# A change to a kernel

A Trainium2 kernel in raw Bass. Each change is traced through the code before it is run; then its result is given, and at the end why.

## The inputs

From the reference program:

~~~python
D_MODEL = 1024
BATCH = 1
SEQ = 1024
DEPTH = 2
GRID_W = 64
CTX_LEN = 256
HEAD_DIM = 64
A_HEADS = 8
A_KV_HEADS = 2
WINDOW = 128
A_BLOCK = 128
A_WIDTH = A_HEADS * HEAD_DIM
A_KV_WIDTH = A_KV_HEADS * HEAD_DIM
A_IN = A_WIDTH + 2 * A_KV_WIDTH
B_GROUPS = 8
B_WIDTH = 512
B_GROUP_DIM = B_WIDTH // B_GROUPS
CHUNK = 128
AB_IN = A_IN + 2 * B_WIDTH
AB_OUT = A_WIDTH + B_WIDTH
C_HEADS = 16
C_WIDTH = C_HEADS * HEAD_DIM
NA_ROWS = 8
NA_COLS = 16
NA_COL_BLOCK = 16
NA_KEY_COLS = 32
RPB_R = 2 * NA_ROWS - 1
RPB_C = 2 * NA_COLS - 1
D_FF = 4 * D_MODEL
ROPE_BASE = 10000.0
LN_EPS = 1e-5
NEG_INF = -1e30
DEEPNORM_ALPHA = (2 * DEPTH) ** 0.25
DEEPNORM_BETA = (8 * DEPTH) ** -0.25
N_EVEN = (DEPTH + 1) // 2
N_ODD = DEPTH // 2
kernel_name = 'hybrid_window_gmlp_natten_prefix_dit'
_drawn_inputs = setup_inputs
def setup_inputs(seed: int = 0) -> dict:
    key = jax.random.key(seed)
    ks = jax.random.split(key, 24)
    f32 = jnp.float32
    def nrm(k, shape, scale):
        return jax.random.normal(k, shape, f32) * scale
    return {
        'x': nrm(ks[0], (BATCH, SEQ, D_MODEL), 1.0),
        'c': nrm(ks[1], (BATCH, D_MODEL), 1.0),
        'ctx': nrm(ks[2], (BATCH, CTX_LEN, D_MODEL), 1.0),
        'c_ctx': nrm(ks[3], (D_MODEL,), 1.0),
        'w_mod': nrm(ks[4], (DEPTH, D_MODEL, 6 * D_MODEL), 0.5 * D_MODEL ** -0.5),
        'b_mod': nrm(ks[5], (DEPTH, 6 * D_MODEL), 0.02),
        'ab_w_in': nrm(ks[6], (N_EVEN, D_MODEL, AB_IN), D_MODEL ** -0.5),
        'a_sink': nrm(ks[7], (N_EVEN, A_HEADS), 1.0),
        'b_ln_g': 1.0 + nrm(ks[8], (N_EVEN, B_WIDTH), 0.02),
        'b_ln_b': nrm(ks[9], (N_EVEN, B_WIDTH), 0.02),
        'b_ws': nrm(ks[10], (N_EVEN, B_GROUPS, CHUNK, CHUNK), CHUNK ** -0.5),
        'b_bs': 1.0 + nrm(ks[11], (N_EVEN, B_GROUPS, CHUNK), 0.02),
        'ab_w_out': nrm(ks[12], (N_EVEN, AB_OUT, D_MODEL), DEEPNORM_BETA * AB_OUT ** -0.5),
        'c_w_in': nrm(ks[13], (N_ODD, D_MODEL, 3 * C_WIDTH), D_MODEL ** -0.5),
        'c_rpb': nrm(ks[14], (N_ODD, C_HEADS, RPB_R, RPB_C), 0.1),
        'c_w_out': nrm(ks[15], (N_ODD, C_WIDTH, D_MODEL), DEEPNORM_BETA * C_WIDTH ** -0.5),
        'ln1_g': 1.0 + nrm(ks[16], (DEPTH, D_MODEL), 0.02),
        'ln1_b': nrm(ks[17], (DEPTH, D_MODEL), 0.02),
        'mlp_w1': nrm(ks[18], (DEPTH, D_MODEL, D_FF), D_MODEL ** -0.5),
        'mlp_w2': nrm(ks[19], (DEPTH, D_FF, D_MODEL), DEEPNORM_BETA * D_FF ** -0.5),
        'ln2_g': 1.0 + nrm(ks[20], (DEPTH, D_MODEL), 0.02),
        'ln2_b': nrm(ks[21], (DEPTH, D_MODEL), 0.02),
    }
def setup_inputs(seed=0):
    import zlib
    import numpy as np
    out = dict(_drawn_inputs(seed))
    spreads = {}
    factors = {'ctx': 5.439,
     'b_mod': 3.33,
     'a_sink': 64.0,
     'b_ln_g': 61.98,
     'b_ln_b': 61.028,
     'b_bs': 62.104,
     'c_rpb': 64.0}
    for name, (base, spread) in spreads.items():
        noise = np.random.default_rng([zlib.crc32(name.encode()), seed]).standard_normal(out[name].shape)
        drawn = base * np.exp(spread * noise) if base else spread * noise
        out[name] = jnp.asarray(drawn.astype(out[name].dtype))
    for name, factor in factors.items():
        out[name] = (out[name] * factor).astype(out[name].dtype)
    return out
~~~

## The kernel

This version passes the check below. Parts that the changes do not touch are left out, as marked.

~~~python
import numpy as np
import concourse.bass as bass
from concourse import mybir
F32 = mybir.dt.float32
F32R = mybir.dt.float32r
ALU = mybir.AluOpType
ACT = mybir.ActivationFunctionType
AXX = mybir.AxisListType.X
P = 128
D = 1024
KT = D // P
SEQ, CTX = 1024, 256
TOK = SEQ + CTX
XT, CT = SEQ // P, CTX // P
DEPTH = 2
HD = 64
FF = 4 * D
FC = 256
NCH = FF // FC
# ... lines 20 to 26 left out
SH_A, SC_A, G_A, SH_M, SC_M, G_M = range(6)
# ... lines 28 to 68 left out
def stage_modulation(nc, io, k):
# ... lines 70 to 76 left out
    s_silu, s_tr, s_col, s_mm, s_add, s_turn, s_mod = [k.sem(f"mod_{x}") for x in ("silu", "tr", "col", "mm", "add", "turn", "mod")]
    s_part = [k.sem(f"mod_w{kt}") for kt in range(KT)]
    with nc.Block() as block:
        @block.sync
        def _(sp):
            sp.dma_start(crow[0:KT, :], io["c"].rearrange("a (k p) -> (a k) p", p=P)).then_inc(s_in, 16)
            sp.dma_start(crow[KT:2 * KT, :], io["c_ctx"].rearrange("(k p) -> k p", p=P)).then_inc(s_in, 16)
            for name, t in (("ident", k.ident), ("eps", k.eps)):
# ... lines 85 to 120 left out
        def _(dve):
# ... lines 122 to 126 left out
            dve.tensor_tensor(mrow[0:ROWS4, :], k.bank[1][0:ROWS4, :], brow[0:ROWS4, :], ALU.add).then_inc(s_add, 1)
            dve.wait_ge(s_turn, 1)
            for half in range(2):
                dst, src, plus = mod_columns(k, 0, half, k.bank[2])
                dve.tensor_scalar(dst, src, plus, None, ALU.add).then_inc(s_mod, 1)
# ... lines 132 to 136 left out
def mod_columns(k, batch, half, bank):
    layer, at = batch // 3, batch % 3 * 16 + 8 * half
    part = batch % 3 * 2 + half
    src = bank.rearrange("p (j q e) -> p q j e", q=QUAD, e=32)[:, 2 * half:2 * half + 2, :, 0:2]
# ... lines 141 to 144 left out
def stage_rows(nc, io, k, layer, kind):
    tag = f"r{layer}{kind}"
    sb = Place(nc, tag, k.after_ht)
    tiles = XT if (layer == DEPTH - 1 and kind) else XT + CT
# ... lines 149 to 153 left out
    if kind == 1:
        wh, wl = sb("wh", [P, KT, D], F32R), sb("wl", [P, KT, D], F32R)
        raw = sb("raw", [P, 2, D])
# ... lines 157 to 159 left out
    if kind < 2:
        xin = sb("xin", [P, xbuf, D])
    res = sb("res", [P, nbuf, D])
    modt = sb("modt", [P, mbuf, KT, P])
    if kind:
        lng, lnb = sb("lng", [P, D]), sb("lnb", [P, D])
    if kind == 2:
        rstd, nbias = sb("rstd", [P, 2, tiles]), sb("nbias", [P, tiles])
    if kind == 1:
        gate = sb("gate", [P, 2, D])
        stats, mv = sb("stats", [P, 2, 2, 6]), sb("mv", [P, 2, 2])
        rstd = sb("rstd", [P, 2, 2])
    if kind == 1:
        raww = nc.alloc_sbuf_tensor_at(f"{tag}_raww", [P, KT, D], F32, offset=shared)
        assert shared + KT * D * 4 <= sb.at
# ... lines 175 to 197 left out
    with nc.Block() as block:
        @block.sync
        def _(sp):
# ... lines 201 to 212 left out
            if kind:
                sp.dma_start(lng[:, :], bass.AP(tensor=io[f"ln{ln}_g"].tensor, offset=layer * D, ap=[[0, P], [1, D]])).then_inc(s_row, 16)
                sp.dma_start(lnb[:, :], bass.AP(tensor=io[f"ln{ln}_b"].tensor, offset=layer * D, ap=[[0, P], [1, D]])).then_inc(s_row, 16)
# ... lines 216 to 243 left out
        def _(pool):
            if kind:
                pool.wait_ge(s_row, 64 if kind == 1 else 32)
            for t in range(0, tiles, 2 if last else 1):
                if last:
                    pool.wait_ge(s_norm, t + 1)
                    pool.tensor_tensor(res[:, t % nbuf, :], res[:, t % nbuf, :], lng[:, :], ALU.mult).then_inc(s_g, 1)
                elif kind == 1:
                    r = res[:, t % nbuf, :]
                    pool.wait_ge(s_dve, C * t + 6)
                    pool.tensor_tensor(r, r, lng[:, :], ALU.mult).then_inc(s_g, 1)
                    pool.wait_ge(s_g, t + 1)
                    pool.tensor_tensor(r, r, lnb[:, :], ALU.add).then_inc(s_b, 1)
        @block.scalar
        def _(act):
# ... lines 259 to 263 left out
            def modulate(t):
# ... lines 265 to 267 left out
                for j in range(KT):
                    col = lambda part: k.mod[:, next_layer, part * KT + j, cond(t):cond(t) + 1]
                    a = act.activation(modt[:, t % mbuf, j, :], k.bank[4 + 2 * (t % 2) + j // 4][:, (j % 4) * P:(j % 4 + 1) * P], ACT.Identity,
                                       scale=col(msc), bias=col(msh))
# ... lines 272 to 283 left out
            if kind == 2:
                act.activation(rstd[:, 0, :], k.mv[:, 0:tiles, 1], ACT.Sqrt, bias=k.eps[:, 0:1]).then_inc(s_std, 1)
            for t in range(tiles):
                if kind == 1 and t + 1 < tiles:
                    high(t + 1)
                if last:
# ... lines 290 to 293 left out
                    act.activation(res[:, t % nbuf, :], y[:, t, :], ACT.Identity, scale=rstd[:, 1, t:t + 1],
                                   bias=nbias[:, t:t + 1]).then_inc(s_norm, 1)
                elif kind == 2:
                    modulate(t)
                elif kind == 1:
                    act.wait_ge(s_dve, C * t + 4)
                    act.activation(rstd[:, t % 2, 0:1], mv[:, t % 2, 1:2], ACT.Sqrt, bias=k.eps[:, 0:1]).then_inc(s_std, 1)
# ... lines 301 to 307 left out
        def _(dve):
            k.clear_last(dve)
            def low(t):
# ... lines 311 to 313 left out
                dve.tensor_tensor(catl[:, t % 2, :, :].rearrange("p j q -> p (j q)"), raw[:, t % 2, :],
                                  f32(cath[:, t % 2, :, :].rearrange("p j q -> p (j q)")), ALU.subtract).then_inc(s_low, 1)
            def split_ht(t):
# ... lines 317 to 320 left out
                for (lo, src_of), (hi, _) in zip(placed(k.htl, t), placed(k.hth, t)):
                    a = dve.tensor_tensor(lo, src_of(modt[:, t % mbuf, :, :]), f32(hi), ALU.subtract)
                a.then_inc(s_hl, 1)
            if kind == 1:
                low(0)
                for u in range(KT):
                    dve.wait_ge(s_whigh, u + 1)
                    dve.tensor_tensor(wl[:, u, :], raww[:, u, :], f32(wh[:, u, :]), ALU.subtract).then_inc(s_wlow, 1)
            if kind == 2:
# ... lines 330 to 333 left out
                if last:
                    dve.scalar_tensor_tensor(out=nbias[:, :], in0=k.mv[:, 0:tiles, 0], scalar=-1.0, in1=rstd[:, 1, :],
                                             op0=ALU.mult, op1=ALU.mult).then_inc(s_dve, 1)
                    for t in [t ^ 1 for t in range(tiles)]:
                        r = res[:, t % nbuf, :]
                        if t % 2:
                            dve.wait_ge(s_norm, t + 1)
                            dve.tensor_tensor(r, r, lng[:, :], ALU.mult).then_inc(s_odd, 1)
# ... lines 342 to 344 left out
                        dve.tensor_tensor(r, r, lnb[:, :], ALU.add).then_inc(s_b, 1)
                    return
                for t in range(tiles + 2):
                    if t < tiles:
# ... lines 349 to 352 left out
                        dve.scalar_tensor_tensor(out=r, in0=y[:, t, :], scalar=k.mv[:, t, 0:1], in1=lng[:, :],
                                                 op0=ALU.subtract, op1=ALU.mult).then_inc(s_dve, 1)
                        dve.wait_ge(s_dve, t + 2)
                        dve.scalar_tensor_tensor(out=r, in0=r, scalar=rstd[:, 1, t:t + 1], in1=lnb[:, :],
                                                 op0=ALU.mult, op1=ALU.add).then_inc(s_b, 1)
# ... lines 358 to 362 left out
            for t in range(tiles):
                if kind == 1 and t + 1 < tiles:
                    low(t + 1)
                if kind:
# ... lines 367 to 373 left out
                    for half in range(2):
                        i = dve.tensor_tensor(r[:, half * 512:half * 512 + 512], k.bank[b + half][:, :],
                                              g[:, half * 512:half * 512 + 512], ALU.mult)
# ... lines 377 to 379 left out
                    dve.scalar_tensor_tensor(out=r, in0=xin[:, t % xbuf, :], scalar=ALPHA, in1=r, op0=ALU.mult,
                                             op1=ALU.add).then_inc(s_dve, 1)
                    dve.wait_ge(s_dve, n + 2)
                    for half in range(2):
                        i = dve.bn_stats(stats[:, t % 2, half, :], r[:, half * 512:half * 512 + 512])
                    i.then_inc(s_dve, 1)
                    dve.wait_ge(s_dve, n + 3)
                    dve.bn_aggr(mv[:, t % 2, :], stats[:, t % 2, :, :].rearrange("p a b -> p (a b)")).then_inc(s_dve, 1)
# ... lines 388 to 392 left out
                    dve.tensor_scalar(r, r, mv[:, t % 2, 0:1], rstd[:, t % 2, 1:2], ALU.subtract, ALU.mult).then_inc(s_dve, 1)
# ... lines 394 to 399 left out
        def _(pe):
# ... lines 401 to 408 left out
            for t in range(tiles):
                if kind == 1:
                    if t >= 2:
                        pe.wait_ge(s_dve, C * (t - 2) + 1)
                    for kt in range(KT):
# ... lines 414 to 417 left out
                        for half in range(2):
                            n = slice(half * 512, half * 512 + 512)
                            o = k.bank[2 * (t % 2) + half][:, :]
# ... lines 421 to 432 left out
def stage_window(nc, io, k):
# ... lines 434 to 477 left out
    s_clear, s_brow, s_mm, s_add, s_turn, s_mod, s_gate = [sem(x) for x in ("clear", "brow", "mm", "add", "turn", "mod", "gate")]
# ... lines 479 to 482 left out
    SCORE_A, SCORE_B = k.pair[0], k.pair[1]
# ... lines 484 to 530 left out
    with nc.Block() as block:
# ... lines 532 to 649 left out
        def _(act):
# ... lines 651 to 669 left out
            def high(g):
# ... lines 671 to 682 left out
                else:
                    act.activation(qh[:, a:a + n], x, ACT.Copy, scale=HD ** -0.5).then_inc(s_hi, 1)
            def exps(n):
                keys = P * len(layout(unit(n)[1])[2]) + 1
                for hh in range(2):
                    act.wait_ge(s_max, 2 * n + hh + 1)
                    x, sm = sx[:, n % 2, hh, 0:keys], small[:, n % 2, hh, :]
                    act.activation(x, x, ACT.Exp, bias=sm[:, 0:1], scale=-1.0, accum_out=sm[:, 1:2]).then_inc(s_exp, 1)
# ... lines 691 to 743 left out
        def _(dve):
            k.clear_last(dve)
            def split(kind, it):
                dve.wait_ge(s_high[kind], it + 1)
                src, dst, h = raw[kind][:, :, :], wl[kind][:, :, :], f32(wh[kind][:, :, :])
                if kind == "v":
                    dve.tensor_tensor(dst, src, h, ALU.subtract).then_inc(s_low[kind], 1)
# ... lines 751 to 754 left out
                for e in range(2):
                    i = dve.tensor_tensor(dst[:, :, e, :], src[:, :, e, :], h[:, :, e, :], ALU.subtract)
                i.then_inc(s_low[kind], 1)
            def rotate(g):
# ... lines 759 to 765 left out
                dve.tensor_tensor(t1[:, 0:n], xq[:, 0:n], rc[:, a:a + n], ALU.mult).then_inc(s_rot, 1)
                for qd in range(4):
                    o, x = slice(32 * (qd ^ 1), 32 * (qd ^ 1) + 32), slice(32 * qd, 32 * qd + 32)
                    i = dve.tensor_tensor(t2[o, 0:n], xq[x, 0:n], rs[x, a:a + n], ALU.mult)
                i.then_inc(s_rot, 1)
                dve.wait_ge(s_rot, c + 2)
                dve.tensor_tensor(rot[:, 0:n], t1[:, 0:n], t2[:, 0:n], ALU.add).then_inc(s_rot, 1)
            def low(g):
# ... lines 774 to 780 left out
                if kind == "k":
                    dve.tensor_tensor(kl[:, a:a + n], x, f32(kh[:, a:a + n]), ALU.subtract).then_inc(s_lo, 1)
                else:
                    dve.scalar_tensor_tensor(out=ql[:, a:a + n], in0=x, scalar=HD ** -0.5, in1=f32(qh[:, a:a + n]),
                                             op0=ALU.mult, op1=ALU.subtract).then_inc(s_lo, 1)
# ... lines 786 to 789 left out
            def maxima(n):
# ... lines 791 to 798 left out
                for hh, two in enumerate((SCORE_A, SCORE_B)):
                    sm = small[:, n % 2, hh, :]
                    dve.tensor_tensor_reduce(sx[:, n % 2, hh, 0:keys], two[:, at:at + keys], table(hh, t), -1.0, 3.0e38,
                                             ALU.add, ALU.min, sm[:, 0:1]).then_inc(s_max, 1)
# ... lines 803 to 810 left out
            def normalise(n):
                keys = P * len(layout(unit(n)[1])[2])
                for hh in range(2):
# ... lines 814 to 817 left out
                    dve.tensor_scalar(x, x, sm[:, 2:3], None, ALU.mult).then_inc(s_p, 1)
            def mod_rows(b):
# ... lines 820 to 824 left out
                dve.tensor_tensor(mrow[0:ROWS4, :], BESIDE[0:ROWS4, :], brow[0:ROWS4, :], ALU.add).then_inc(s_add, 1)
            def mod_parts(b):
                dve.wait_ge(s_turn, b)
                for half in range(2):
                    dst, src, plus = mod_columns(k, b, half, BESIDE)
                    dve.tensor_scalar(dst, src, plus, None, ALU.add).then_inc(s_mod, 1)
# ... lines 831 to 844 left out
            for n in range(N + 1):
# ... lines 846 to 863 left out
                for u in gate_splits.get(n, ()):
                    dve.wait_ge(s_ghigh, u + 1)
                    dve.tensor_tensor(gwl[:, u % 4, :, :], graw[:, u % 2, :, :], f32(gwh[:, u % 4, :, :]), ALU.subtract).then_inc(s_glow, 1)
# ... lines 867 to 1010 left out
def stage_mix(nc, io, k):
    sb = Place(nc, "gate", k.after_ht)
    T = XT + CT
# ... lines 1014 to 1019 left out
    stats, mv, rstd = sb("stats", [P, 2, 6]), sb("mv", [P, T, 2]), sb("rstd", [P, 2, T])
# ... lines 1021 to 1027 left out
    with nc.Block() as block:
# ... lines 1029 to 1045 left out
        def _(act):
# ... lines 1047 to 1050 left out
            act.activation(rstd[:, 0, :], mv[:, :, 1], ACT.Sqrt, bias=k.eps[:, 0:1]).then_inc(s_std, 1)
# ... lines 1052 to 1060 left out
        def _(pool):
            pool.wait_ge(s_in, 64)
            for t in range(0, T, 2):
                x = vn[:, t, :]
                pool.wait_ge(s_dve, t // 2 * 3 + 2)
                pool.tensor_tensor(x, x, lng[:, :], ALU.mult).then_inc(s_ln, 1)
                pool.wait_ge(s_ln, t + 1)
                pool.tensor_tensor(x, x, lnb[:, :], ALU.add).then_inc(s_ln, 1)
        @block.vector
        def _(dve):
            k.clear_last(dve)
            for t in range(T):
                dve.wait_ge(s_gelu, t + 1)
                dve.bn_stats(stats[:, t % 2, :], gv[:, t, :]).then_inc(s_stat, 1)
                dve.wait_ge(s_stat, 2 * t + 1)
                dve.bn_aggr(mv[:, t, :], stats[:, t % 2, :]).then_inc(s_stat, 1)
                if t == 3:
                    dve.wait_ge(s_wst, 1)
                    for half in range(2):
                        dve.tensor_copy(wst[:, 4 * half:4 * half + 4, :], k.bank[4 + half][:, :].rearrange("p (g q) -> p g q", q=P)).then_inc(s_wsc, 1)
# ... lines 1081 to 1085 left out
            def combine(t):
# ... lines 1087 to 1091 left out
                for half in range(2):
                    dve.tensor_tensor(bo[:, t % 2, 256 * half:256 * (half + 1)].rearrange("p (g c) -> p g c", g=4),
                                      k.bank[2 * e + half][:, :].rearrange("p (g e c) -> p g e c", g=4, e=2)[:, :, t % 2, :],
                                      bst[:, 4 * half:4 * half + 4].unsqueeze(2).broadcast_to([P, 4, 64]), ALU.add).then_inc(s_bo, 1)
                dve.wait_ge(s_bo, B * t + 2)
                dve.wait_ge(s_gelu_u, t + 1)
                dve.tensor_tensor(bo[:, t % 2, :], bo[:, t % 2, :], uu[:, t, :], ALU.mult).then_inc(s_bo, 1)
            for t in range(0, T, 2):
                n = t // 2 * 3 + 1
                dve.tensor_scalar(vn[:, t, :], gv[:, t, :], mv[:, t, 0:1], rstd[:, 1, t:t + 1], ALU.subtract, ALU.mult).then_inc(s_dve, 1)
                dve.scalar_tensor_tensor(out=vn[:, t + 1, :], in0=gv[:, t + 1, :], scalar=mv[:, t + 1, 0:1], in1=lng[:, :],
                                         op0=ALU.subtract, op1=ALU.mult).then_inc(s_dve, 1)
                dve.wait_ge(s_dve, n + 2)
                dve.scalar_tensor_tensor(out=vn[:, t + 1, :], in0=vn[:, t + 1, :], scalar=rstd[:, 1, t + 1:t + 2], in1=lnb[:, :],
                                         op0=ALU.mult, op1=ALU.add).then_inc(s_dve, 1)
# ... lines 1107 to 1140 left out
def stage_attention(nc, io, k):
# ... lines 1142 to 1172 left out
    SCORE_A, SCORE_B = k.pair[0], k.pair[1]
# ... lines 1174 to 1213 left out
    with nc.Block() as block:
        @block.sync
        def _(sp):
            def weights(kind, it):
                if it:
                    sp.wait_ge(s_low[kind], it)
                col = "qkv".index(kind) * D + it * P
# ... lines 1221 to 1250 left out
        def _(pool):
# ... lines 1252 to 1256 left out
            for it in range(G):
# ... lines 1258 to 1261 left out
                for hh in range(2):
                    pool.tensor_tensor(tab[:, hh, W:W + 3 * P].rearrange("p (b r c) -> p b r c", b=3, c=BLK),
                                       skew[:, hh, :, 0:3 * BLK].rearrange("p r (b c) -> p b r c", b=3),
                                       rowm[:, :].rearrange("p (b r c) -> p b r c", b=3, c=BLK), ALU.add).then_inc(s_edge, 1)
# ... lines 1266 to 1268 left out
                for hh in range(2):
                    pool.tensor_tensor(tab[:, hh, 0:3 * P], tab[:, hh, W:W + 3 * P], colm[:, :], ALU.add).then_inc(s_mid, 1)
        @block.scalar
        def _(act):
# ... lines 1273 to 1277 left out
            def high(g):
# ... lines 1279 to 1285 left out
                else:
                    act.activation(qh[:, it % 2, a:a + n], x, ACT.Copy, scale=HD ** -0.5).then_inc(s_hi, 1)
            def exps(n):
                keys = P * len(layout(unit(n)[1])[2])
                for hh in range(2):
                    act.wait_ge(s_max, 2 * n + hh + 1)
                    x, sm = sx[:, n % 2, hh, 0:keys], small[:, n % 2, hh, :]
                    act.activation(x, x, ACT.Exp, bias=sm[:, 0:1], scale=-1.0, accum_out=sm[:, 1:2]).then_inc(s_exp, 1)
# ... lines 1294 to 1323 left out
        def _(dve):
            k.clear_last(dve)
            def split(kind, it):
                dve.wait_ge(s_high[kind], it + 1)
                dve.tensor_tensor(wl[kind][:, :, :], raw[kind][:, :, :], f32(wh[kind][:, :, :]), ALU.subtract).then_inc(s_low[kind], 1)
            def low(g):
# ... lines 1330 to 1334 left out
                if kind == "k":
                    dve.tensor_tensor(kl[:, it % KB, a:a + n], x, f32(kh[:, it % KB, a:a + n]), ALU.subtract).then_inc(s_lo, 1)
                else:
                    dve.scalar_tensor_tensor(out=ql[:, it % 2, a:a + n], in0=x, scalar=HD ** -0.5, in1=f32(qh[:, it % 2, a:a + n]),
                                             op0=ALU.mult, op1=ALU.subtract).then_inc(s_lo, 1)
# ... lines 1340 to 1343 left out
            def maxima(n):
# ... lines 1345 to 1354 left out
                for hh, two in enumerate((SCORE_A, SCORE_B)):
                    sm = small[:, n % 2, hh, :]
                    dve.tensor_tensor_reduce(sx[:, n % 2, hh, 0:keys], two[:, at:at + keys], table(hh, t), -1.0, 3.0e38,
                                             ALU.add, ALU.min, sm[:, 0:1]).then_inc(s_max, 1)
# ... lines 1359 to 1366 left out
            def normalise(n):
                keys = P * len(layout(unit(n)[1])[2])
                for hh in range(2):
# ... lines 1370 to 1373 left out
                    dve.tensor_scalar(x, x, sm[:, 2:3], None, ALU.mult).then_inc(s_p, 1)
# ... lines 1375 to 1500 left out
def stage_block(nc, io, k, layer):
    tiles = XT + CT if layer == 0 else XT
# ... lines 1503 to 1506 left out
    wh, wl = rb("wh", [P, KT, D], F32R), rb("wl", [P, KT, D], F32R)
    raw = rb("raw", [P, 2, D])
    cath, catl = rb("cath", [P, 2, KT, P], F32R), rb("catl", [P, 2, KT, P], F32R)
    shared = rb.at
    xres = rb("xin", [P, 1, D])
    res = rb("res", [P, 2, D])
    modt = rb("modt", [P, 1, KT, P])
    lng, lnb = rb("lng", [P, D]), rb("lnb", [P, D])
    rgate = rb("gate", [P, 2, D])
    rstats, rmv, rstd = rb("stats", [P, 2, 2, 6]), rb("mv", [P, 2, 2]), rb("rstd", [P, 2, 2])
    raww = nc.alloc_sbuf_tensor_at(f"{rtag}_raww", [P, KT, D], F32, offset=shared)
    assert shared + KT * D * 4 <= rb.at
# ... lines 1519 to 1522 left out
    s_dve, s_std, s_g, s_b, s_tr, s_mod, s_hh, s_hl, s_half = [rsem(x) for x in ("dve", "std", "g", "b", "tr", "mod", "hh", "hl", "half")]
# ... lines 1524 to 1527 left out
    NG, M = len(groups), FC // P
    J = NG * M
    NB1 = 3 if J % 3 == 0 else 4
# ... lines 1531 to 1533 left out
    wbh, wbl = sb("wbh", [P, M, D], F32R), sb("wbl", [P, M, D], F32R)
    rawa, rawb = sb("rawa", [P, M, KT, P]), sb("rawb", [P, M, D])
    ath, atl = sb("ath", [P, M, tiles * P], F32R), sb("atl", [P, M, tiles * P], F32R)
    rel, sq = sb("rel", [P, 2, 512]), sb("sq", [P, 2, 512])
    stats = sb("stats", [P, 2, 2, 6])
    final = layer == DEPTH - 1
    if final:
        growt, lng2, lnb2 = k.y[:, XT, :], k.y[:, XT + 1, :], sb("lnb2", [P, D])
        fmv, fstd = sb("fmv", [P, 2, 2]), sb("fstd", [P, 2, 2])
# ... lines 1543 to 1550 left out
    s_h, s_relu, s_sq, s_ath, s_atl, s_w2, s_y = [sem(x) for x in ("h", "relu", "sq", "ath", "atl", "w2", "y")]
    s_gate, s_x, s_gated, s_res, s_mom = sem("gate"), [sem("x0"), sem("x1")], sem("gated"), sem("res"), sem("mom")
    s_grow, s_lnrow, s_bg, s_fstd, s_fin = sem("grow"), sem("lnrow"), sem("bg"), sem("fstd"), sem("fin")
    s_yx, s_out, s_centre, s_frec = [sem(f"yx{t}") for t in range(XT)], [sem("out0"), sem("out1")], sem("centre"), sem("frec")
# ... lines 1555 to 1560 left out
    def over_steps(eng, body):
        body(0)
        with eng.Fori(1, NCH) as c:
            body(c)
    with nc.Block() as block:
        @block.sync
        def _(sp):
# ... lines 1568 to 1586 left out
            for t, name in ((lng, "ln1_g"), (lnb, "ln1_b")):
                sp.dma_start(t[:, :], bass.AP(tensor=io[name].tensor, offset=layer * D, ap=[[0, P], [1, D]])).then_inc(s_row, 16)
# ... lines 1589 to 1592 left out
            for t in range(tiles):
# ... lines 1594 to 1601 left out
                if final and t == tiles - 1:
# ... lines 1603 to 1610 left out
                    for x, name in ((lng2, "ln2_g"), (lnb2[:, :], "ln2_b")):
                        sp.dma_start(x, bass.AP(tensor=io[name].tensor, offset=layer * D, ap=[[0, P], [1, D]])).then_inc(s_lnrow, 16)
# ... lines 1613 to 1630 left out
            if final:
                for t in range(tiles):
                    sp.wait_ge(s_fin, t + 1)
                    sp.dma_start(rows(k.out[0], t, True), k.y[:, t, :]).then_inc(s_out[t % 2], 16)
                for i in range(2):
                    sp.wait_ge(s_out[i], 16 * (tiles // 2))
                return
            sp.wait_ge(s_alow, M * NCH)
            for i in range(2):
                sp.wait_ge(s_store[i], 16 * len(range(i, tiles, 2)))
            for t in range(tiles):
                if t == 2:
                    sp.wait_ge(s_blow, M * NCH)
                    for c in range(2):
                        sp.dma_start(gate[:, c, :].rearrange("p (j q) -> p j q", q=P),
                                     bass.AP(tensor=k.gate_dram.tensor, offset=((layer * 2 + 1) * 2 * KT + c) * P,
                                             ap=[[0, P], [2 * P, KT], [1, P]])).then_inc(s_gate, 16)
                if t >= 2:
                    sp.wait_ge(s_res, t - 1)
                sp.dma_start(xin[t % 2], rows(k.x_dram, t, layer == 1)).then_inc(s_x[t % 2], 16)
        @block.scalar
        def _(act):
            def high(t):
                act.wait_ge(s_raw[t % 2], 16 * (t // 2 + 1))
                if t >= 2:
                    act.wait_ge(s_yps, t - 1)
                act.activation(cat_of(cath, t), raw[:, t % 2, :], ACT.Copy).then_inc(s_high, 1)
            def modulate(t):
                act.wait_ge(s_tr, t + 1)
                if t:
                    act.wait_ge(s_hl, t)
                for j in range(KT):
                    col = lambda part: k.mod[:, layer, part * KT + j, cond(t):cond(t) + 1]
                    a = act.activation(modt[:, 0, j, :], k.bank[turn_bank(t) + j // 4][:, (j % 4) * P:(j % 4 + 1) * P], ACT.Identity,
                                       scale=col(SC_M), bias=col(SH_M))
                a.then_inc(s_mod, 1)
                act.wait_ge(s_mod, t + 1)
                act.activation(k.hth[:, :, t * P:(t + 1) * P], modt[:, 0, :, :], ACT.Copy).then_inc(s_hh, 1)
            def first_high():
                act.wait_ge(s_half, 1)
                for m in range(M):
                    act.wait_ge(s_first[m], 16)
                    act.activation(wah[:, m, :, :], raw_first[tiles % 2 ^ m], ACT.Copy).then_inc(s_ahigh, 1)
            high(0)
            for u in range(KT):
                act.wait_ge(s_raww[u], 16)
                act.activation(wh[:, u, :], raww[:, u, :], ACT.Copy).then_inc(s_whigh, 1)
            for t in range(tiles):
                if t + 1 < tiles:
                    high(t + 1)
                else:
                    first_high()
                act.wait_ge(s_dve, C * t + 4)
                act.activation(rstd[:, t % 2, 0:1], rmv[:, t % 2, 1:2], ACT.Sqrt, bias=k.eps[:, 0:1]).then_inc(s_std, 1)
                if t:
                    modulate(t - 1)
            modulate(tiles - 1)
            act.wait_ge(s_hl, tiles)
            act.wait_ge(s_b, tiles)
            for i in range(2):
                act.wait_ge(s_store[i], 16 * len(range(i, tiles, 2)))
            def step(c):
                for m in range(M):
                    if not starts(c):
                        wait(act, s_rawa[m], 16 * c)
                        wait(act, s_h, J * c)
                        act.activation(wah[:, m, :, :], rawa[:, m, :, :], ACT.Copy).then_inc(s_ahigh, 1)
                for g, (a, n) in enumerate(groups):
                    if g == NG - 1:
                        for m in range(M):
                            if final:
                                wait(act, s_bg, M * c + m + 1)
                            else:
                                wait(act, s_rawb[m], 16 * (c + 1))
                            wait(act, s_w2, tiles * c)
                            act.activation(wbh[:, m, :], rawb[:, m, :], ACT.Copy).then_inc(s_bhigh, 1)
                    for m in range(M):
                        j = J * c + g * M + m
                        jj = g * M + m
                        wait(act, s_h, j + 1)
                        wait(act, s_sq, j - 1)
                        wait(act, s_ath, j - 1)
                        act.activation(rel[:, m % 2, 0:n], k.bank[4 + jj % NB1][:, 0:n], ACT.Relu).then_inc(s_relu, 1)
                        wait(act, s_relu, j + 1)
# ... lines 1715 to 1723 stand in the diff
            for t in range(tiles):
                r = res[:, t % 2, :]
                pool.wait_ge(s_dve, C * t + 6)
                pool.tensor_tensor(r, r, lng[:, :], ALU.mult).then_inc(s_g, 1)
                pool.wait_ge(s_g, t + 1)
                pool.tensor_tensor(r, r, lnb[:, :], ALU.add).then_inc(s_b, 1)
            def step(c):
                for m in range(M):
                    if not starts(c):
                        wait(pool, s_ahigh, M * c + m + 1)
                        pool.tensor_tensor(wal[:, m, :, :], rawa[:, m, :, :], f32(wah[:, m, :, :]), ALU.subtract).then_inc(s_alow, 1)
                for g, (a, n) in enumerate(groups):
                    if final and g == NG - 1:
                        for m in range(M):
                            if starts(c):
                                pool.wait_ge(s_grow, 16)
                            wait(pool, s_rawb[m], 16 * (c + 1))
                            pool.tensor_tensor(rawb[:, m, :], rawb[:, m, :], growt, ALU.mult).then_inc(s_bg, 1)
                    for m in range(M):
                        j = J * c + g * M + m
                        wait(pool, s_relu, j + 1)
                        wait(pool, s_atl, j - 1)
                        r = rel[:, m % 2, 0:n]
                        pool.tensor_tensor(sq[:, m % 2, 0:n], r, r, ALU.mult).then_inc(s_sq, 1)
            over_steps(pool, step)
            if final:
                return
            pool.wait_ge(s_gate, 32)
            for t in range(tiles):
                pool.wait_ge(s_y, tiles * NCH + t + 1)
                pool.tensor_tensor(k.y[:, t, :], k.y[:, t, :], gate[:, cond(t), :], ALU.mult).then_inc(s_gated, 1)
        @block.vector
        def _(dve):
            k.clear_last(dve)
            def low(t):
                dve.wait_ge(s_high, t + 1)
                if t >= 2:
                    dve.wait_ge(s_yps, t - 1)
                dve.tensor_tensor(cat_of(catl, t), raw[:, t % 2, :], f32(cat_of(cath, t)), ALU.subtract).then_inc(s_low, 1)
            def split_ht(t):
                at = slice(t * P, (t + 1) * P)
                dve.wait_ge(s_hh, t + 1)
                dve.tensor_tensor(k.htl[:, :, at], modt[:, 0, :, :], f32(k.hth[:, :, at]), ALU.subtract).then_inc(s_hl, 1)
            def first_low():
                for m in range(M):
                    dve.wait_ge(s_ahigh, m + 1)
                    dve.tensor_tensor(wal[:, m, :, :], raw_first[tiles % 2 ^ m], f32(wah[:, m, :, :]), ALU.subtract).then_inc(s_alow, 1)
            def begin_y(first, end):
                for t in range(first, end):
                    if final:
                        dve.wait_ge(s_yx[t], 16)
                        dve.tensor_scalar(k.y[:, t, :], k.y[:, t, :], ALPHA, None, ALU.mult).then_inc(s_y, 1)
                    else:
                        dve.memset(k.y[:, t, :], 0.0).then_inc(s_y, 1)
            low(0)
            for u in range(KT):
                dve.wait_ge(s_whigh, u + 1)
                dve.tensor_tensor(wl[:, u, :], raww[:, u, :], f32(wh[:, u, :]), ALU.subtract).then_inc(s_wlow, 1)
            dve.wait_ge(s_row, 64)
            for t in range(tiles):
                if t + 1 < tiles:
                    low(t + 1)
                else:
                    first_low()
                n, r = C * t, res[:, t % 2, :]
                if t >= 2:
                    dve.wait_ge(s_store[t % 2], 16 * (t // 2))
                    dve.wait_ge(s_tr, t - 1)
                dve.wait_ge(s_yps, t + 1)
                for half in range(2):
                    cols = slice(half * 512, half * 512 + 512)
                    i = dve.tensor_tensor(r[:, cols], k.bank[2 * (t % 2) + half][:, :], rgate[:, cond(t), cols], ALU.mult)
                i.then_inc(s_dve, 1)
                dve.wait_ge(s_dve, n + 1)
                dve.wait_ge(s_xr, 16 * (t + 1))
                dve.scalar_tensor_tensor(out=r, in0=xres[:, 0, :], scalar=ALPHA, in1=r, op0=ALU.mult, op1=ALU.add).then_inc(s_dve, 1)
                dve.wait_ge(s_dve, n + 2)
                for half in range(2):
                    i = dve.bn_stats(rstats[:, t % 2, half, :], r[:, half * 512:half * 512 + 512])
                i.then_inc(s_dve, 1)
                dve.wait_ge(s_dve, n + 3)
                dve.bn_aggr(rmv[:, t % 2, :], rstats[:, t % 2, :, :].rearrange("p a b -> p (a b)")).then_inc(s_dve, 1)
                if t >= 2:
                    split_ht(t - 2)
                dve.wait_ge(s_std, t + 1)
                dve.reciprocal(rstd[:, t % 2, 1:2], rstd[:, t % 2, 0:1]).then_inc(s_dve, 1)
                dve.wait_ge(s_dve, n + 5)
                dve.tensor_scalar(r, r, rmv[:, t % 2, 0:1], rstd[:, t % 2, 1:2], ALU.subtract, ALU.mult).then_inc(s_dve, 1)
            begin_y(0, 0 if final else 2)
            split_ht(tiles - 2)
            begin_y(0 if final else 2, XT - 2 if final else XT)
            split_ht(tiles - 1)
            begin_y(XT - 2 if final else XT, tiles)
            def sum_tile(c, t):
                n = tiles * c + t
                wait(dve, s_w2, n + 1)
                wait(dve, s_y, n + 1)
                dve.tensor_tensor(k.y[:, t, :], k.y[:, t, :], k.pair[t % 2][:, :], ALU.add).then_inc(s_y, 1)
            def residual(t):
                y = k.y[:, t, :]
                dve.wait_ge(s_gated, t + 1)
                dve.wait_ge(s_x[t % 2], 16 * (t // 2 + 1))
                dve.scalar_tensor_tensor(out=y, in0=xin[t % 2], scalar=ALPHA, in1=y, op0=ALU.mult, op1=ALU.add).then_inc(s_res, 1)
                dve.wait_ge(s_res, t + 1)
                for half in range(2):
                    i = dve.bn_stats(stats[:, t % 2, half, :], k.y[:, t, half * 512:half * 512 + 512])
# ... lines 1830 to 1853 stand in the diff
                        for t in tiles_of(g):
                            sum_tile(c - 1, t)
                    if g == NG - 1:
                        for m in range(M):
                            wait(dve, s_bhigh, M * c + m + 1)
                            dve.tensor_tensor(wbl[:, m, :], rawb[:, m, :], f32(wbh[:, m, :]), ALU.subtract).then_inc(s_blow, 1)
                    for m in range(M):
                        j = J * c + g * M + m
                        wait(dve, s_sq, j + 1)
                        wait(dve, s_ath, j + 1)
                        dve.tensor_tensor(atl[:, m, a:a + n], sq[:, m % 2, 0:n], f32(ath[:, m, a:a + n]), ALU.subtract).then_inc(s_atl, 1)
            over_steps(dve, step)
            if final:
# ... lines 1867 to 1873 stand in the diff
            for t in range(tiles + 2):
                if t < tiles:
                    sum_tile(NCH - 1, t)
                if t >= 2:
                    residual(t - 2)
        @block.tensor
        def _(pe):
            def transposes(t):
                pe.wait_ge(s_b, t + 1)
                if t >= 2:
                    pe.wait_ge(s_mod, t - 1)
                for j in range(KT):
                    i = pe.transpose(k.bank[turn_bank(t) + j // 4][:, (j % 4) * P:(j % 4 + 1) * P], res[:, t % 2, j * P:(j + 1) * P], k.ident[:, :])
                i.then_inc(s_tr, 1)
            for t in range(tiles):
                if t >= 2:
                    pe.wait_ge(s_dve, C * (t - 2) + 1)
                for kt in range(KT):
                    if t == 0:
                        pe.wait_ge(s_wlow, kt + 1)
                    if kt == 0:
                        pe.wait_ge(s_low, t + 1)
                    for half in range(2):
                        n = slice(half * 512, half * 512 + 512)
                        o = k.bank[2 * (t % 2) + half][:, :]
                        pe.matmul(o, cath[:, t % 2, kt, :], wh[:, kt, n], start=kt == 0, stop=False)
                        pe.matmul(o, cath[:, t % 2, kt, :], wl[:, kt, n], start=False, stop=False)
                        i = pe.matmul(o, catl[:, t % 2, kt, :], wh[:, kt, n], start=False, stop=kt == KT - 1)
                    if t == tiles - 1 and kt == 3:
                        i.then_inc(s_half, 1)
                i.then_inc(s_yps, 1)
                if t:
                    transposes(t - 1)
            def second(c, g):
                for t in tiles_of(g):
                    n = tiles * c + t
                    wait(pe, s_y, tiles + n - 1)
                    wait(pe, s_atl, J * c + M * (g + 1))
                    wait(pe, s_blow, M * (c + 1))
                    ts = slice(t * P, t * P + P)
                    for half in range(2):
                        o, cols = k.bank[2 * (t % 2) + half][:, :], slice(half * 512, half * 512 + 512)
                        for m in range(M):
                            pe.matmul(o, ath[:, m, ts], wbh[:, m, cols], start=m == 0, stop=False)
                            pe.matmul(o, ath[:, m, ts], wbl[:, m, cols], start=False, stop=False)
                            i = pe.matmul(o, atl[:, m, ts], wbh[:, m, cols], start=False, stop=m == M - 1)
                    i.then_inc(s_w2, 1)
            def step(c):
                for g, (a, n) in enumerate(groups):
                    if starts(c):
                        if g == 0:
                            pe.wait_ge(s_mod, tiles - 2)
                        if g == 1:
                            transposes(tiles - 1)
                        pe.wait_ge(s_hl, tiles_of(g)[-1] + 1)
                    else:
                        second(c - 1, g)
                    for m in range(M):
                        jj = g * M + m
                        wait(pe, s_alow, M * c + m + 1)
                        wait(pe, s_relu, J * c + jj + 1 - NB1)
                        o = k.bank[4 + jj % NB1][:, 0:n]
                        for kt in range(KT):
                            xh, xl = k.hth[:, kt, a:a + n], k.htl[:, kt, a:a + n]
                            pe.matmul(o, wah[:, m, kt, :], xh, start=kt == 0, stop=False)
                            pe.matmul(o, wah[:, m, kt, :], xl, start=False, stop=False)
                            i = pe.matmul(o, wal[:, m, kt, :], xh, start=False, stop=kt == KT - 1)
                        i.then_inc(s_h, 1)
            over_steps(pe, step)
            for g in range(NG):
                second(NCH - 1, g)
def constants():
    out = {"ident": np.eye(P, dtype=np.float32)}
    tok = np.arange(SEQ)
    n_pairs = HD // 4
    freqs = (np.float32(10000.0) ** (-np.arange(n_pairs, dtype=np.float32) / n_pairs)).astype(np.float32)
    row, col = (tok // GRID_W).astype(np.float32), (tok % GRID_W).astype(np.float32)
    ang = np.concatenate([row[:, None] * freqs, col[:, None] * freqs], axis=-1).astype(np.float32)
    cos, sin = np.cos(ang).T, np.sin(ang).T
    out["rope_c"] = np.ascontiguousarray(np.tile(cos, (4, 1))).astype(np.float32)
# ... lines 1954 to 1963 left out
    out["eps"] = np.full((P, 1), EPS, np.float32)
    return out
def build(nc, io, out):
# ... lines 1967 to 1970 left out
    for name, shape in (("ident", [P, P]), ("eps", [P, 1]), ("mod", [P, 2, 48, 2]), ("ccol", [P, 2 * KT])):
# ... lines 1972 to 1974 left out
    k.ident, k.eps, k.mod, k.ccol = (small[x] for x in ("ident", "eps", "mod", "ccol"))
# ... lines 1976 to 1979 left out
    k.y = nc.alloc_sbuf_tensor_at("y", [P, XT + CT, D], F32, offset=k.y_at)
    k.mv = nc.alloc_sbuf_tensor_at("moments", [P, XT + CT, 2], F32, offset=k.y_at + (XT + CT) * D * 4)
    k.after_y = k.y_at + (XT + CT) * D * 4 + 96
    assert (XT + CT) * 2 * 4 <= 96
    pairs = [nc.alloc_psum_tensor(f"pair{i}", [P, 1024], F32) for i in range(4)]
    k.pair = pairs
    k.bank = [pairs[i // 2][:, (i % 2) * 512:(i % 2) * 512 + 512] for i in range(8)]
    k.x_dram = nc.dram_tensor("x_rows", [TOK, D], F32, kind="Internal").ap()
    k.cat_dram = nc.dram_tensor("cat_cols", [D, TOK], F32, kind="Internal").ap()
# ... lines 1989 to 1999 left out
def kernel(**inputs):
# ... lines 2001 to 2010 left out
    out = nc.dram_tensor("out_x", (1, SEQ, D), F32, kind="ExternalOutput").ap()
# ... lines 2012 to 2014 left out
~~~

## The check

Each version is built for the chip and then run in the instruction-level simulator with its race detector on. The run must end, and the outputs must be finite and agree with the reference within bounds. A version can fail by a data race, a semaphore race, a deadlock, NaN or inf, wrong values, a read of memory that it has not written, or a refusal by the build. The simulator fills memory that was never written with NaN and refuses most reads of bytes that still belong to an earlier tile.

## Change 1, to the kernel above

~~~diff
--- before.py
+++ after.py
@@ -1715,9 +1715,13 @@
                         act.activation(ath[:, m, a:a + n], rel[:, m % 2, 0:n], ACT.Square).then_inc(s_ath, 1)
             over_steps(act, step)
             if final:
+                act.wait_ge(s_sq, J * NCH)
                 for t in range(tiles):
-                    act.wait_ge(s_mom, 2 * t + 2)
-                    act.activation(fstd[:, t % 2, 0:1], fmv[:, t % 2, 1:2], ACT.Sqrt, bias=k.eps[:, 0:1]).then_inc(s_fstd, 1)
+                    act.wait_ge(s_mom, t + 1)
+                    act.activation(rel[:, :, :].rearrange("p a b -> p (a b)"), k.y[:, t, :], ACT.Square, bias=fmv[:, t % 2, 0:1],
+                                   accum_out=fmv[:, t % 2, 1:2]).then_inc(s_centre, 1)
+                    act.wait_ge(s_centre, t + 1)
+                    act.activation(fstd[:, t % 2, 0:1], fmv[:, t % 2, 1:2], ACT.Sqrt, bias=k.eps[:, 0:1], scale=1.0 / D).then_inc(s_fstd, 1)
         @block.gpsimd
         def _(pool):
             pool.wait_ge(s_row, 64)
@@ -1830,24 +1834,25 @@
                 i.then_inc(s_mom, 1)
                 dve.wait_ge(s_mom, 2 * t + 1)
                 dve.bn_aggr(k.mv[:, t, :], stats[:, t % 2, :, :].rearrange("p a b -> p (a b)")).then_inc(s_mom, 1)
-            def moments_bn(t):
-                sum_tile(NCH - 1, t)
-                dve.wait_ge(s_y, tiles * NCH + t + 1)
-                for half in range(2):
-                    i = dve.bn_stats(stats[:, t % 2, half, :], k.y[:, t, half * 512:half * 512 + 512])
-                i.then_inc(s_mom, 1)
-                dve.wait_ge(s_mom, 2 * t + 1)
-                dve.bn_aggr(fmv[:, t % 2, :], stats[:, t % 2, :, :].rearrange("p a b -> p (a b)")).then_inc(s_mom, 1)
-                dve.wait_ge(s_mom, 2 * t + 2)
-                dve.scalar_tensor_tensor(out=k.y[:, t, :], in0=k.y[:, t, :], scalar=fmv[:, t % 2, 0:1], in1=lng2,
-                                         op0=ALU.subtract, op1=ALU.mult).then_inc(s_res, 1)
+            def moments_sum(t):
+                n = tiles * (NCH - 1) + t
+                dve.wait_ge(s_w2, n + 1)
+                dve.wait_ge(s_y, n + 1)
+                if t >= 2:
+                    dve.wait_ge(s_fstd, t - 1)
+                dve.tensor_tensor_reduce(k.y[:, t, :], k.y[:, t, :], k.pair[t % 2][:, :], 1.0, 0.0,
+                                         ALU.add, ALU.add, stats[:, t % 2, 0, 0:1]).then_inc(s_y, 1)
+                dve.wait_ge(s_y, tiles + n + 1)
+                dve.tensor_scalar(fmv[:, t % 2, 0:1], stats[:, t % 2, 0, 0:1], -1.0 / D, None, ALU.mult).then_inc(s_mom, 1)
             def finish(t):
+                y = k.y[:, t, :]
+                dve.wait_ge(s_centre, t + 1)
+                dve.scalar_tensor_tensor(out=y, in0=y, scalar=fmv[:, t % 2, 0:1], in1=lng2, op0=ALU.add, op1=ALU.mult).then_inc(s_res, 1)
                 dve.wait_ge(s_fstd, t + 1)
                 dve.reciprocal(fstd[:, t % 2, 1:2], fstd[:, t % 2, 0:1]).then_inc(s_frec, 1)
                 dve.wait_ge(s_frec, t + 1)
                 dve.wait_ge(s_res, t + 1)
-                dve.scalar_tensor_tensor(out=k.y[:, t, :], in0=k.y[:, t, :], scalar=fstd[:, t % 2, 1:2], in1=lnb2[:, :],
-                                         op0=ALU.mult, op1=ALU.add).then_inc(s_fin, 1)
+                dve.scalar_tensor_tensor(out=y, in0=y, scalar=fstd[:, t % 2, 1:2], in1=lnb2[:, :], op0=ALU.mult, op1=ALU.add).then_inc(s_fin, 1)
             def step(c):
                 for g, (a, n) in enumerate(groups):
                     if not starts(c):
@@ -1867,7 +1872,7 @@
                 dve.wait_ge(s_lnrow, 32)
                 for t in range(tiles + 1):
                     if t < tiles:
-                        moments_bn(t)
+                        moments_sum(t)
                     if t:
                         finish(t - 1)
                 return
~~~

### Trace

1. Hunks in order.
 - ACT tail (final only): one wait on `s_sq` at `J * NCH`. Per tile it waits `s_mom` at t+1, runs a Square of `k.y[:, t, :]` into `rel` with bias `fmv[.,0]` and accumulator `fmv[.,1]` (`s_centre`), waits on that, then runs Sqrt with `scale=1.0 / D` into `fstd[.,0]`.
 - DVE: `moments_bn` becomes `moments_sum`. The last add is a `tensor_tensor_reduce` of `k.y` and `k.pair[t % 2]`, with its sum in `stats[:, t % 2, 0, 0:1]`. A `tensor_scalar` then writes minus the mean to `fmv[.,0]`.
 - DVE `finish`: the centring stt moves here, behind `s_centre`, with op0 add.
 - The call is renamed.

2. Sizes for the final layer. `tiles = XT` = 8, FC = 256 gives M = 2, and NCH = 16. `rel` holds [P, 2, 512] = 1024 fp32 per partition, so the rearranged view has 1024 elements, the same as `k.y[:, t, :]`. The definition of `groups` is left out. `J = NG * M` is used symbolically, and every j of each step increments `s_sq` once on the pool, so the total is J * NCH. The new wait can therefore be met, because no pool wait depends on the ACT tail.

3. Does anything still use `rel` when Square(0) writes all of it? Its readers are the pool's `sq` multiply and ACT's own Square into `ath`. The pool reads are closed by `act.wait_ge(s_sq, J * NCH)`. The ACT reads count in `s_ath`. ACT passes `s_mom` ≥ 1 only after DVE has issued `moments_sum(0)`. DVE comes to that after its last step, which waited `wait(dve, s_ath, j + 1)` with j = J*NCH-1. All `ath` squares have completed by then. The Relu writes precede those squares through `wait(act, s_relu, j + 1)`. The next trip's write of `rel` follows `act.wait_ge(s_centre, t + 1)`.

4. Semaphore arithmetic of the last add.
 - `begin_y` gives 8 increments of `s_y`, and the sums of chunks 0 to 14 give 120 more, so 128 stand before `moments_sum(0)`.
 - For t=0, n = 120. The waits are `s_w2` ≥ 121 and `s_y` ≥ 121, and 121 is the increment of chunk 14, tile 0 (8 + 112 + 1). This is right.
 - After the reduce the count is 129, and the wait `tiles + n + 1` = 129 agrees.
 - For t=7, n = 127: `s_w2` ≥ 128, and the later wait is 136, the full total.
 - PE's `wait(pe, s_y, tiles + n - 1)` for n = 122 asks for 129, the reduce of tile 0, which has finished reading pair 0. PE and DVE therefore stay apart on banks 0 to 3, and ACT's tail touches no PSUM.

5. Is the reduce legal, and what does it compute? `maxima` calls it with -1.0, 3.0e38, add, min, and `exps` uses its output with `scale=-1.0` and its result as bias. That fixes the meaning: output = (in0 + in1) * scale, result = fold by op1 starting from the given scalar. With 1.0, 0.0, add, add, the output is y + pair and the result is the row sum. There is one PSUM input only, which the Trainium skill's PSUM page allows for VectorE (two would read the second as zeros). The output equals in0 element for element. Everything is fp32. `tensor_tensor` style ops have no two-port mode, so the split-half overlap hazard does not arise.

6. Same-engine read after write: the VectorE page warns that a [P,1] statistic is read stale without a wait. Sum to `tensor_scalar`: `dve.wait_ge(s_y, tiles + n + 1)` stands between them. `fmv[.,0]` to the stt in `finish`: `s_centre` ≥ t+1 implies that ACT had seen `s_mom` ≥ t+1. Reciprocal to final stt: the `s_frec` wait. Stt to stt on y: the `s_res` wait, t+1 with one increment per tile. On ACT, accumulator to Sqrt: `act.wait_ge(s_centre, t + 1)`. Each pair has its wait.

7. Could `s_mom` reach t+1 too early? In the final layer, `residual` is not reached because of `return`, so only the `tensor_scalar` increments it, once per tile. The value t+1 follows both `fmv[.,0]` and the completed y. `s_centre` has printed increments only in the ACT tail. Its declaration is in the unchanged code beside `s_frec`.

8. Slot reuse, by hand. DVE order: sum(0), sum(1), finish(0), sum(2), finish(1), sum(3), and so on to sum(7), finish(6), finish(7).
 - sum(2) rewrites `stats` slot 0 and `fmv` slot 0. Before it, `s_fstd` ≥ 1 shows that Square(0) and Sqrt(0) finished reading. Stt(0) of `finish(0)` was waited by `s_res` ≥ 1, and `tensor_scalar(0)` was implied by `s_mom`.
 - Square(2) writes `fmv[.,0,1]` after `s_mom` ≥ 3, which follows `s_fstd` ≥ 1, hence after Sqrt(0) read it.
 - Sqrt(2) overwrites `fstd[.,0,0]`. Reciprocal(0) was waited through `s_frec` ≥ 1 before sum(2).
 - Reciprocal(2) overwrites `fstd[.,0,1]`, which the last stt of `finish(0)` read. That stt lies on the same in-order DVE queue, ahead of sum(2) and sum(3), whose completions are waited on.
 - At the end, sum(7) waits `s_fstd` ≥ 6, and finish(7) asks 8 of `s_centre`, `s_fstd`, `s_frec` and `s_res`. All are produced.

9. Is y overwritten while ACT reads it? Square(t) reads `k.y[:, t, :]`. The in-place stt comes after `dve.wait_ge(s_centre, t + 1)`. sum(t+1) touches another row. The store follows `s_fin`. `lng2` lies in row XT+1 and `lnb2` is its own tensor, so `rel` hits neither. Both are loaded before use by the kept `dve.wait_ge(s_lnrow, 32)`.

10. Is there a cycle? sum(0) and sum(1) need only PE. Square(0) needs sum(0). finish(0) needs Square(0) and Sqrt(0). sum(2) needs Sqrt(0). ACT needs nothing from `finish` except through later sums. PE needs `s_y` from the sums only. No loop closes.

11. Values. The bias is -mean, so Square(y - mean) accumulates D * var. Sqrt(acc/D + eps) is the standard deviation, matching the previous population variance. Op0 `ALU.add` of -mean times `lng2`, then times the reciprocal plus `lnb2`, is the same norm. The sum is taken from the updated y with no cancellation beyond fp32. `accum_out` starts fresh per instruction, as `exps` relies on for its row sums. ScalarE takes [P,1] bias and a scale immediate, and its operands are all SBUF fp32.

12. Weighing. No fault was found. The riskiest new access is ACT's full-width write into `rel`, closed against the pool by `act.wait_ge(s_sq, J * NCH)` and against the `ath` squares by DVE's `s_ath` waits ahead of `s_mom`. Next is the in-place stt, closed by `s_centre`. What remains is that the `wait` helper and the placement lines are unseen. The forecast is a pass.

Verdict before the run: it passes the check (chance of passing: 90 in 100).

### Result

The version passed the check. It also gave the right result on a Trainium2 chip.

## Why change 1 passed

A near version deadlocked:

~~~text
DeadlockException: Deadlock detected!
simulate(): machine quiescent with 18 timeline(s) still parked — deadlock:
  The program has branches, so an instruction said to be still to come may never run.
  Core 0: PE is stuck at I-16655 (EventSemaphore, just before kernel.py:1922): m1_y (Sem254) is 128 and must be >= 129. Everyt
~~~

From that version to this one:

~~~diff
--- before.py
+++ after.py
@@ -1718,5 +1718,5 @@
                 act.wait_ge(s_sq, J * NCH)
                 for t in range(tiles):
-                    act.wait_ge(s_mom, 2 * t + 2)
+                    act.wait_ge(s_mom, t + 1)
                     act.activation(rel[:, :, :].rearrange("p a b -> p (a b)"), k.y[:, t, :], ACT.Square, bias=fmv[:, t % 2, 0:1],
                                    accum_out=fmv[:, t % 2, 1:2]).then_inc(s_centre, 1)
@@ -1842,6 +1842,6 @@
                     dve.wait_ge(s_fstd, t - 1)
                 dve.tensor_tensor_reduce(k.y[:, t, :], k.y[:, t, :], k.pair[t % 2][:, :], 1.0, 0.0,
-                                         ALU.add, ALU.add, stats[:, t % 2, 0, 0:1]).then_inc(s_mom, 1)
-                dve.wait_ge(s_mom, 2 * t + 1)
+                                         ALU.add, ALU.add, stats[:, t % 2, 0, 0:1]).then_inc(s_y, 1)
+                dve.wait_ge(s_y, tiles + n + 1)
                 dve.tensor_scalar(fmv[:, t % 2, 0:1], stats[:, t % 2, 0, 0:1], -1.0 / D, None, ALU.mult).then_inc(s_mom, 1)
             def finish(t):
~~~

The change replaces the last `sum_tile`, and with it that add's increment of `s_y`. PE still counts on those increments: `second(NCH - 1, g)` runs `wait(pe, s_y, tiles + n - 1)` with n = 120 + t. For t = 2 that is 129. `begin_y` gives 8 and chunks 0 to 14 give 120, so 128 stand before the tail; only the reduce of tile 0 can supply the next. The passing version ends the reduce with `.then_inc(s_y, 1)`, so the count becomes 129 and `pair[0]` is released to PE after DVE has read it.

The near version ended the same reduce with `.then_inc(s_mom, 1)`. Its message reads "m1_y (Sem254) is 128 and must be >= 129": PE is parked before tile 2's matmuls. Without `s_w2` at 123, DVE's sum of tile 2 cannot start. Nothing else raises `s_y` there.

Moving the increment also changes what `s_mom` counts. It now rises once per tile, so ACT's `act.wait_ge(s_mom, t + 1)` is met only by the `tensor_scalar` that wrote the bias. The sum's own read is held by `dve.wait_ge(s_y, tiles + n + 1)`, which is 129 for t = 0. The rule comes from the code's counts and the message.

The trace in hindsight. The forecast was right. Step 4 decided it: 128 before the tail, 129 after tile 0's reduce, PE's demand of 129 at n = 122; the message shows the same two numbers. Step 7's single `s_mom` count per tile also recounts. Step 10 holds, but "PE needs `s_y` from the sums only" is the very link that broke in the near version and was passed over in a line. Step 7 says `s_centre` is declared "beside `s_frec`", which is true. Step 9's statement that `lng2` and `lnb2` do not meet `rel` rests partly on placement lines left out; the pass settles that in the simulator, and the chip run gave the right result.

To carry over. When an instruction that incremented a semaphore is replaced, list every engine that waits on that semaphore and recount the total at the last trips, here PE's release of a PSUM pair. Recount too the waits on the semaphore that the new instruction increments.
